# A change to a kernel

A Trainium2 kernel in raw Bass. Each change is traced through the code before it is run; then its result is given, and at the end why.

## The inputs

From the reference program:

~~~python
D_MODEL = 1024
BATCH = 1
SEQ = 512
DEPTH = 1
GRID_W = 64
CTX_LEN = 256
N_Q_HEADS = 8
N_KV_HEADS = 2
HEAD_DIM = 64
GROUP = N_Q_HEADS // N_KV_HEADS
ATTN_DIM = N_Q_HEADS * HEAD_DIM
KV_DIM = N_KV_HEADS * HEAD_DIM
CONV_DIM = D_MODEL - ATTN_DIM
MIX_DIM = ATTN_DIM + CONV_DIM
CONV_K = 3
OFF_K = ATTN_DIM
OFF_V = OFF_K + KV_DIM
OFF_B = OFF_V + KV_DIM
OFF_C = OFF_B + CONV_DIM
OFF_U = OFF_C + CONV_DIM
MIX_IN_DIM = OFF_U + CONV_DIM
D_FF = 2816
N_MOD = 9
ROPE_THETA = 10000.0
Q_BLOCK = 128
ATTN_SCALE = HEAD_DIM ** -0.5
EPS = 1e-6
CHUNK = 64
N_META = 16
DN_HEADS = 8
DN_DK = 128
DN_DV = 256
DN_CONV = 4
DN_QK = DN_HEADS * DN_DK
DN_V = DN_HEADS * DN_DV
SB_HEADS = 8
SB_DH = 128
SB_W = SB_HEADS * SB_DH
SB_BLOCK = 128
D_FF_2 = -(-8 * D_MODEL // (3 * 256)) * 256
PROJ_WIDTH = 2 * DN_QK + 2 * DN_V + 2 * DN_HEADS + 3 * SB_W + 2 * D_MODEL
RMS_EPS = 1e-6
L2_EPS = 1e-6
_drawn_inputs = setup_inputs
def setup_inputs(seed=0):
    out = dict(first_inputs(seed))
    for name, value in second_inputs(seed + 1).items():
        if name != "x":
            out[name + "_2"] = value
    return out
def setup_inputs(seed=0):
    import zlib
    import numpy as np
    out = dict(_drawn_inputs(seed))
    spreads = {}
    factors = {'norm_ffn1': 5.793,
     'q_norm': 8.0,
     'k_norm': 8.0,
     'attn_out_norm': 4.316,
     'conv_out_norm': 4.358,
     'norm_ffn2': 6.478,
     'norm_mix_gain_2': 4.062,
     'dn_out_norm_gain_2': 8.0,
     'sb_q_norm_gain_2': 27.492,
     'sb_k_norm_gain_2': 26.957,
     'norm_ffn_gain_2': 12.953}
    for name, (base, spread) in spreads.items():
        noise = np.random.default_rng([zlib.crc32(name.encode()), seed]).standard_normal(out[name].shape)
        drawn = base * np.exp(spread * noise) if base else spread * noise
        out[name] = __import__('jax').numpy.asarray(drawn.astype(out[name].dtype))
    for name, factor in factors.items():
        out[name] = (out[name] * factor).astype(out[name].dtype)
    return out
~~~

## The kernel

This version passes the check below. Parts that the changes do not touch are left out, as marked.

~~~python
from contextlib import ExitStack
import concourse.bass as bass
from concourse import mybir
BASE = 16512
TOP = 229344
P = 128
F32 = mybir.dt.float32
F32R = mybir.dt.float32r
ALU = mybir.AluOpType
ACT = mybir.ActivationFunctionType
AX = mybir.AxisListType
D = 1024
KT = 8
# ... lines 14 to 16 left out
T2 = 528
NH = 8
# ... lines 19 to 21 left out
EPS = 1e-6
SMALL = {}
# ... lines 24 to 30 left out
NSMALL = _at
CONST = {}
# ... lines 33 to 40 left out
def unit_plan():
    plan = []
    def ada(j):
        plan.extend(("w_ada", 8 * j + i, 8, False) for i in range(8))
    def ffn(n):
        for p, (f0, nf) in enumerate(FF_PARTS):
# ... lines 47 to 49 left out
            plan.extend((f"w_out{n}_{p}", o, nf, True) for o in range(KT))
# ... lines 51 to 55 left out
    ada(6)
    ada(7)
    plan.extend(("w_mix_in", i, 8, True) for i in range(19))
    ada(8)
    plan.extend(("w_mix_out", i, 8, True) for i in range(8))
    ffn(2)
    plan.append(("w_proj", 0, 8, True))
    dn = [[("w_proj", 1 + 6 * h + i, 8, True) for i in range(6)] for h in range(NH)]
# ... lines 64 to 73 stand in the diff
    plan += sb[1]
    for h in range(NH):
        nxt = sb[h + 2] if h + 2 < NH else []
        plan += nxt[:1] + (sbb[h - 1] if h else []) + nxt[1:]
    plan += sbb[NH - 1]
    plan += [("w_proj", 81 + i, 8, True) for i in range(8)]
# ... lines 80 to 85 stand in the diff
        self.ctx = ctx
        self.engines = {"pe": nc.tensor, "act": nc.scalar, "dve": nc.vector, "pool": nc.gpsimd, "sp": nc.sync}
        self.queue = {e: [] for e in self.engines}
        self.sem = {e: self.semaphore(f"s_{e}") for e in ("pe", "act", "dve", "pool")}
        self.count = {e: 0 for e in self.sem}
# ... lines 91 to 96 stand in the diff
        for tok in after:
            if tok is None:
                continue
            name, sem, value = tok
# ... lines 101 to 107 stand in the diff
        if not mark:
            self.queue[eng].append(instruction)
            return None
# ... lines 111 to 116 stand in the diff
    def dma(self, eng, out, in_, name_sem, after=()):
        name, sem = name_sem
# ... lines 119 to 147 stand in the diff
    def put(self, name, shape, dt=F32):
        n = 4
        for d in shape[1:]:
            n *= d
        t = self.nc.alloc_sbuf_tensor_at(name, shape, dt, offset=self.at)
        self.at += (n + 31) // 32 * 32
        assert self.at <= TOP, (name, self.at - TOP)
        return t
class Bank:
# ... lines 157 to 167 stand in the diff
class Weights:
    RAW = 4
    PARTS = 3
    AHEAD = 2
    def __init__(self, q, mem, dram, plan):
        self.q, self.dram, self.plan = q, dram, plan
        sb = lambda name, dt: mem.put(name, [P, 8, P], dt)
        self.raw = [sb(f"w_raw{i}", F32) for i in range(self.RAW)]
        self.hi = [sb(f"w_hi{i}", F32R) for i in range(self.PARTS)]
        self.lo = [sb(f"w_lo{i}", F32R) for i in range(self.PARTS)]
        self.sems = [(f"s_w{i}", q.semaphore(f"s_w{i}")) for i in range(self.RAW)]
        self.loaded = []
        self.raw_free = {}
        self.part_free = []
        self.split = {}
        self.n_split = 0
        self.n_unit = 0
        self.used = 0
        self.now = None
        self.lo_engine = "dve"
        self.pump()
    def pump(self):
        while len(self.loaded) < len(self.plan):
# ... lines 191 to 193 left out
            name, i, nt, _ = self.plan[n]
            s = n % self.RAW
            self.loaded.append(self.q.dma("sp", self.raw[s][:, 0:nt, :].rearrange("p a b -> p (a b)"),
                                          self.dram[name][i], self.sems[s], self.raw_free.get(n - self.RAW, ())))
    def split_next(self):
        n = self.n_split
        self.n_split += 1
        name, i, nt, parts = self.plan[n]
# ... lines 202 to 207 left out
        free = [self.part_free[m - self.PARTS]] if m >= self.PARTS else []
# ... lines 209 to 214 left out
    def next(self, key):
        n = self.n_unit
        self.n_unit += 1
        name, i, nt, parts = self.plan[n]
        assert (name, i) == key, (key, self.plan[n])
        while self.n_split < len(self.plan) and self.n_split <= n + self.AHEAD:
            if self.used - len(self.part_free) >= self.PARTS and self.plan[self.n_split][3]:
                break
            self.split_next()
        self.now = n
        if parts:
            return self.split[n]
        return self.raw[n % self.RAW][:, 0:nt, :], None, [self.loaded[n]]
    def release(self, tok):
        if self.plan[self.now][3]:
            self.part_free.append(tok)
# ... lines 231 to 236 stand in the diff
        owed += ratio
        while owed >= 1:
            owed -= 1
            if next(filler, "end") == "end":
                owed = -1e9
    for _ in filler:
        pass
def run(steps):
    while True:
        try:
            next(steps)
        except StopIteration as e:
            return e.value
def program(nc, ins, out):
    with ExitStack() as ctx:
# ... lines 252 to 254 left out
        for name, reg in (("pe", block.tensor), ("act", block.scalar), ("dve", block.vector),
                          ("pool", block.gpsimd), ("sp", block.sync)):
            def run(eng, name=name):
                for step in q.queue[name]:
                    step(eng)
# ... lines 260 to 262 left out
COLS2 = [(0, 264), (264, 264)]
def halves(ap, cols):
    if cols == COLS2:
        return ap.rearrange("p (a b) -> p a b", a=2)[:, :, 0:264]
    return ap[:, 0:sum(n for _, n in cols)]
def as_halves(ap, cols):
    return ap.rearrange("p (a b) -> p a b", a=2) if cols == COLS2 else ap
class Ops:
    def __init__(self, q, mem, ins):
        self.q = q
        self.small = mem.put("small", [P, NSMALL])
        self.const = mem.put("const", [P, NCONST])
        self.t_small = q.dma("act", self.small[:], ins["small"], ("s_load", q.semaphore("s_load")))
        self.t_const = q.dma("act", self.const[:], ins["const"], ("s_load2", q.semaphore("s_load2")))
    def sm(self, name, i=0, n=1, rows=(0, P)):
        a, _ = SMALL[name]
        return self.small[rows[0]:rows[1], a + i:a + i + n]
    def cs(self, name, r=P, n=P, i=0):
        a, _ = CONST[name]
        return self.const[0:r, a + i * P:a + i * P + n]
    def product_steps(self, key, xh, xl, cols, pool, ready):
        q = self.q
        wh, wl, t_w = self.W.next(key)
        b = pool.take()
        nt = wh.shape[1]
        tok = None
        for k in range(nt):
            after = [*(t_w if k == 0 else ()), *(b.free if k == 0 else ()),
                     ready[k] if isinstance(ready, list) else ready]
            for i, (c0, n) in enumerate(cols):
                for p, (w, x) in enumerate(((wh, xh), (wh, xl), (wl, xh))):
                    end = i == len(cols) - 1 and k == nt - 1 and p == 2
                    tok = q.mm(b.ap[:, i * 512:i * 512 + n], w[:, k, :], x[:, k, c0:c0 + n], k == 0 and p == 0,
# ... lines 296 to 302 stand in the diff
        return run(self.product_steps(*args))
    def parts(self, hi, lo, src, after=(), eng="dve"):
        t = self.q.copy(hi, src, after)
        return self.q.tt(lo, src, hi.bitcast(F32), ALU.subtract, [t, *after], eng=eng)
    def rstd(self, src, scale, eps, v, t, y, after):
        q = self.q
        a = q.ts(v, src, scale, eps, ALU.mult, ALU.add, after)
        b = q.act(t, v, ACT.Ln, [a])
        c = q.act(y, t, ACT.Exp, [b], scale=-0.5)
        q.stt(t, y, -0.5, v, ALU.mult, ALU.mult, [c])
        q.tt(t, t, y, ALU.mult)
        return a, q.stt(y, t, 1.5, y, ALU.add, ALU.mult)
class Stats:
    def __init__(self, o, acc, sq, cols):
        self.o, self.acc, self.sq, self.cols = o, acc, sq, cols
        self.n = 0
        self.free = [None, None]
        self.t = None
    def add(self, src, after):
# ... lines 322 to 329 left out
    def finish(self, pool, dim, v, t, y, after=()):
        q, cols = self.o.q, self.cols
        b = pool.take()
        for i, (c0, n) in enumerate(cols):
# ... lines 334 to 337 left out
        b.free = [f]
        return r
def build(q, ins, out):
    nc, ctx = q.nc, q.ctx
    ps = ctx.enter_context(nc.psum_tensor("ps", [P, 8, 512], F32))
    flat = ps[:].rearrange("p a b -> p (a b)")
    mem = Mem(nc, BASE)
    o = Ops(q, mem, ins)
    W = o.W = Weights(q, mem, ins, unit_plan())
    sm, cs = o.sm, o.cs
# ... lines 348 to 351 left out
    def load(name, dst, src, after=(), eng="act"):
        return q.dma(eng, dst, src, (name, q.semaphore(name)), after)
    def everyone():
        return [q.last(e) for e in q.sem]
    def barrier(*more):
        toks = everyone() + list(more)
        for eng in q.sem:
            q.wait(eng, toks)
# ... lines 360 to 369 left out
    mem = Mem(nc, low)
    mixc = mem.put("mixc", [P, 4, TX])
    att = mem.put("att", [P, 4, TX])
    mem = Mem(nc, high)
# ... lines 374 to 376 left out
    X = mem.put("X", [P, KT, T1])
# ... lines 378 to 381 left out
    def ada(j, pool):
        toks = []
        for u in range(2):
            b = pool.take()
            for v in range(4):
                w, _, t_w = W.next(("w_ada", 8 * j + 4 * u + v))
# ... lines 388 to 401 left out
        b.free = [q.tt(M[:, j, :, :], b.ap[:, 0:16].rearrange("p (a b) -> p a b", b=2), bias, ALU.add, [m])]
# ... lines 403 to 405 left out
    def modulate(X, y, r, groups, A, B, h, l, s):
        out_toks = []
        for k in range(KT):
            t = s[k % len(s)]
            before = [out_toks[k - len(s)]] if k >= len(s) else []
# ... lines 411 to 453 left out
    t_x = load("s_x", X[:].rearrange("p a b -> p (a b)"), ins["x"])
# ... lines 455 to 485 left out
    mem = Mem(nc, after_xn)
# ... lines 487 to 499 left out
    PT = [mem.put(f"PT{i}", [P, 6, TX]) for i in range(2)]
# ... lines 501 to 506 left out
        raw, v, w, y, sqv = (a[:, 0:T] for a in qkt)
        e = q.copy(raw, halves(b.ap, cols), [tok, q.last("dve"), q.last("pool")])
        b.free = [e]
        a = q.act(sqv, raw, ACT.Square, [e])
        b2 = pool.take()
        for i, (c0, n) in enumerate(cols):
            m = q.mm(b2.ap[:, c0:c0 + n], c1("ones64"), sqv[:, c0:c0 + n], True, True, [a, t_c1, *b2.free])
        f, r = o.rstd(b2.ap[:, 0:T], 1.0 / 64, EPS, v, w, y, [m])
        b2.free = [f]
# ... lines 516 to 522 left out
        b3.free = [x2]
# ... lines 524 to 527 left out
        b, tok = o.product(("w_mix_in", i), xh, xl, cols, pool, t)
# ... lines 529 to 535 left out
    b.free = [e]
    for half in range(2):
# ... lines 538 to 542 left out
        src = b.ap[:, 0:384].rearrange("p (a b) -> p a b", b=P)
# ... lines 544 to 553 left out
    for bb in pool.banks + poolo.banks + poolc.banks:
        bb.free = list(all_free)
# ... lines 556 to 574 left out
    def attention_steps():
        norm_tok, tr_tok, ev_tok = {}, {}, {}
        pv_tok = {}
        bo = None
# ... lines 579 to 594 left out
        def turn(n):
            h, qb, z = n // 4, n % 4, n % 2
            b = pool.take()
            for i in range(6):
                c0 = i * P if i < 3 else 512 + (i - 3) * P
                m = q.tr(b.ap[:, c0:c0 + P], pr[z][:, i * P:(i + 1) * P], cs("ident"), [norm_tok[n], *b.free],
                         mark=i == 5)
            tr_tok[n] = m
            src = b.ap.rearrange("p (a b) -> p a b", a=2)[:, :, 0:384].rearrange("p a (b c) -> p a b c", c=P)
            dst = PT[h % 2][:, :, qb * P:(qb + 1) * P].rearrange("p (a b) c -> p a b c", a=2)
# ... lines 605 to 607 left out
        def values(h):
            nonlocal bo
            pair, par, g = h // 2, h % 2, h // 4
            if par == 0:
                bo = poolo.take()
# ... lines 613 to 634 left out
    mem = Mem(nc, high)
# ... lines 636 to 650 left out
    for half, (src, gain) in enumerate(((mixc, "conv_out"), (att, "attn_out"))):
# ... lines 652 to 655 left out
        done = []
# ... lines 657 to 663 left out
        b, tok = o.product(("w_mix_out", k), mh, ml, COLSX, pool, t)
        b.free = [q.stt(XV[:, k, :], b.ap[:, 0:TX], M[:, 5, k, 0:1], XV[:, k, :], ALU.mult, ALU.add,
                        [tok, *t_h])]
# ... lines 667 to 672 left out
    r = st.finish(pool, D, tmx[0], tmx[1], tmx[4], [q.last("act")])
    st = Stats(o, tm[5], [tm[2], tm[3]], COLS2)
    for k in range(KT):
        m = q.stt(XV[:, k, :], XV[:, k, :], sm("final_norm", k), tmx[4], ALU.mult, ALU.mult, [r])
        st.add(H[:, k, :], [m])
    t_spill = load("s_hsp", h_spill, H[:], everyone(), "sp")
    r = st.finish(pool, D, tm[0], tm[1], tm[4], [q.last("act")])
    t_n = scaled(H, tm[4], r, "norm_mix2", Nh, Nl, [tm[0], tm[1], tm[2], tm[3]])
    barrier(t_spill)
# ... lines 682 to 687 stand in the diff
    stick(o, Mem(nc, after_n), Nh, Nl, acc, pool, chain)
    barrier()
    W.lo_engine = "dve"
    t_h = load("s_hback", H[:], h_spill, [t_spill, *everyone()], "sp")
    pool = pairs(0, 4)
    t = [o.parts(Nh[:, k, :], Nl[:, k, :], acc[:, k, :]) for k in range(KT)]
    st = Stats(o, tm[5], [tm[2], tm[3]], COLS2)
    for k in range(KT):
        b, tok = o.product(("w_o2", k), Nh, Nl, COLS2, pool, t)
        x = as_halves(H[:, k, :], COLS2)
        b.free = [q.tt(x, x, halves(b.ap, COLS2), ALU.add, [tok, t_h])]
        st.add(H[:, k, :], b.free)
    r = st.finish(pool, D, tm[0], tm[1], tm[4], [q.last("act")])
    t = scaled(H, tm[4], r, "norm_ffn_2", Nh, Nl, [tm[0], tm[1], tm[2], tm[3]])
    t = ffn("3", H, COLS2, None, Nh, Nl, hh, hl, None, pool, ([tm[0], tm[1]], [tm[2], tm[3]]), t, None)
    t = load("s_out", out, H[:, :, 16:T2], [t], "sp")
    q.wait("sp", [t])
def delta_net(o, mem, ins, hn_h, hn_l, t_n, acc, pool, chain):
    q, W, sm, cs = o.q, o.W, o.sm, o.cs
    WIDE = [(0, P, 4), (4, 16, 1)]
    GROUPS = [(0, P, 2), (2, P, 2), (4, 16, 1)]
    SIZES = [P] * 4 + [16]
    ha = lambda ap: as_halves(ap, COLS2)
# ... lines 711 to 735 stand in the diff
    t_z = q.do("pool", lambda e: e.memset(gbt[:], 0.0))
    b, tok = o.product(("w_proj", 0), hn_h, hn_l, COLS2, pool, t_n)
    za, ea, la = (rm[i][0:8, :] for i in range(3))
    eb = rm[3][32:40, :]
    q.ts(ha(za), halves(b.ap, COLS2)[0:8], sm("dt_bias", 0, 1, (0, 8)), None, ALU.add, None, [tok])
    q.stt(ea, za, -1.0, za, ALU.mult, ALU.max)
    f = q.ts(ha(eb), halves(b.ap, COLS2)[32:40], -1.0, None, ALU.mult, None)
    b.free = [f]
    t = q.act(ea, ea, ACT.Exp, [f], scale=-1.0)
    t = q.act(la, ea, ACT.Ln, [t], bias=1.0)
    q.act(eb, eb, ACT.Exp, [f])
    al = rm[4][0:8, 0:1]
    t = q.act(al, sm("a_log", 0, 1, (0, 8)), ACT.Exp)
    q.ts(za, za, 0.0, None, ALU.max, None)
    q.tt(za, za, la, ALU.add, [t])
    q.ts(za, za, al, -1.0, ALU.mult, ALU.mult)
    q.do("dve", lambda e: e.memset(ea, 1.0))
    for c, n in enumerate(SIZES):
        s = slice(c * P, c * P + n)
        q.do("dve", lambda e, s=s: e.tensor_tensor_scan(gbt[0:8, s], ea[:, s], za[:, s], 0.0, ALU.mult, ALU.add),
             [t_z])
    q.ts(eb, eb, 1.0, None, ALU.add, None)
    t_g = q.do("dve", lambda e: e.reciprocal(gbt[32:40, :], eb))
    b = pool.take()
    for c, n in enumerate(SIZES):
# ... lines 761 to 840 stand in the diff
                m2 = q.mm(b2.ap[0:n, c * n:(c + 1) * n], kf[:, cc], qf[:, cc], True, True, b2.free,
# ... lines 842 to 904 stand in the diff
                for c in range(C):
                    m = q.mm(b.ap[0:n, c * n:(c + 1) * n], Xm[0:n, c0 + c, 0:n], UT[0:n, 0, c0 + c, 0:n], True,
                             True, [t_x[c0], t_ut[c0], *b.free], mark=c == C - 1)
                if both:
# ... lines 909 to 915 stand in the diff
                else:
                    a = UT[0:n, 0, c0:c0 + C, 0:n]
                    d = b.ap[0:n, 0:C * n].rearrange("p (a b) -> p a b", b=n)
# ... lines 919 to 991 stand in the diff
                k8 = 4 * u + j
                b = pool.take()
                for i, (c0, n) in enumerate(COLS2):
                    for k in range(2):
                        for p, (w, x) in enumerate(((wh, oh), (wh, ol), (wl, oh))):
                            end = k == 1 and p == 2
                            tok = q.mm(b.ap[:, 512 * i:512 * i + n], w[:, 2 * j + k, :], x[:, k, c0:c0 + n],
                                       k == 0 and p == 0, end, [*t_w, t_in, *b.free], mark=end and i == 1)
# ... lines 1000 to 1024 stand in the diff
    ha = lambda ap: as_halves(ap, COLS2)
    accs = mem.put("accs", [P, KT, T2])
    rm = [mem.put(f"sr{i}", [P, T2])[:] for i in range(5)]
    Fs = [mem.put(f"sbf{s}", [P, 3, T2]) for s in range(2)]
    vts = [mem.put(f"vt{i}", [P, 5, P]) for i in range(2)]
    Zs = [mem.put(f"Z{i}", [P, 5, T2]) for i in range(2)]
    SPs = [mem.put(f"SP{i}", [P, 5, T2]) for i in range(2)]
    oh = mem.put("sbh", [P, 1, T2], F32R)
    ol = mem.put("sbl", [P, 1, T2], F32R)
    oc = mem.put("oc", [P, T2])
    ready, used = [None, None], [None, None]
    z_used = [None, None]
    t_o = [None]
    o_free = [None]
# ... lines 1039 to 1041 left out
            b, tok = yield from o.product_steps(("w_proj", base + k), hn_h, hn_l, COLS2, pool, None)
# ... lines 1043 to 1049 left out
    def project(h):
        s = h % 2
        for i in range(3):
            b, tok = yield from o.product_steps(("w_proj", 49 + 3 * h + i), hn_h, hn_l, COLS2, pool, None)
            dst = Fs[s][:, i, :]
# ... lines 1055 to 1077 left out
    def scores(h):
        s = h % 2
        qf, kf, vf = (Fs[s][:, i, :] for i in range(3))
        Z, SP, vt = Zs[s], SPs[s], vts[s]
        t_in = [ready[s], state["t"]]
        free = z_used[s]
        for c0, n, C in ((0, P, 4), (4, 16, 1)):
# ... lines 1085 to 1134 left out
        for c0, w in COLS2:
# ... lines 1136 to 1148 left out
        t_o[0] = state["oc"] = o.parts(oh[:, 0, :], ol[:, 0, :], oc[:], [e, o_free[0]])
        yield
    def branch(h, t_in):
        wh, wl, t_w = W.next(("w_bsb", h))
        for k in range(KT):
            b = pool.take()
            for i, (c0, n) in enumerate(COLS2):
                for p, (w, x) in enumerate(((wh, oh), (wh, ol), (wl, oh))):
                    tok = q.mm(b.ap[:, 512 * i:512 * i + n], w[:, k, :], x[:, 0, c0:c0 + n], p == 0, p == 2,
                               [*t_w, t_in, *b.free], mark=p == 2 and i == 1)
            a = ha(accs[:, k, :])
            if h == 0:
                b.free = [q.ts(a, halves(b.ap, COLS2), 1.0, None, ALU.mult, None, [tok])]
            else:
                b.free = [q.tt(a, a, halves(b.ap, COLS2), ALU.add, [tok])]
            if k % 2:
                yield
        W.release(tok)
        o_free[0] = tok
    def both(one, two):
        for _ in one:
# ... lines 1170 to 1177 left out
        def filler(h=h, t_prev=t_o[0]):
            p = project(h + 2) if h + 2 < NH else iter(())
            for _ in zip(range(8), p):
                yield
            if h:
                yield from branch(h - 1, t_prev)
            yield from p
# ... lines 1185 to 1193 left out
    def put(name, a, at=0):
        c[:, CONST[name][0] + at:CONST[name][0] + at + a.shape[1]] = a
# ... lines 1196 to 1212 left out
    tok = np.arange(TX)
    inv = (np.float32(10000.0) ** (-np.arange(16, dtype=np.float32) / np.float32(16))).astype(np.float32)
    row = (tok // 64).astype(np.float32)
    col = (tok % 64).astype(np.float32)
# ... lines 1217 to 1225 left out
def kernel(**inputs):
# ... lines 1227 to 1235 left out
    sm = np.zeros((P, NSMALL), np.float32)
    def put(name, v, rows=P):
        s, n = SMALL[name]
        sm[0:rows, s:s + n] = v
# ... lines 1240 to 1274 left out
        for base in (768, 1280, 1792):
# ... lines 1276 to 1287 left out
    a["w_proj"] = _tiles(np, np.concatenate(order, axis=1))
# ... lines 1289 to 1293 left out
    ins = {n: nc.dram_tensor("in_" + n, v.shape, F32, kind="ExternalInput").ap() for n, v in a.items()}
# ... lines 1295 to 1299 left out
~~~

## The check

Each version is built for the chip and then run in the instruction-level simulator with its race detector on. The run must end, and the outputs must be finite and agree with the reference within bounds. A version can fail by a data race, a semaphore race, a deadlock, NaN or inf, wrong values, a read of memory that it has not written, or a refusal by the build. The simulator fills memory that was never written with NaN and refuses most reads of bytes that still belong to an earlier tile. The race detector takes semaphore waits and drains, with what follows from them, as order. Queue order serves between TensorE's matmuls and transposes, except in the row-tile case below; on another engine it does not order a compute instruction's write after an earlier compute instruction's read, whatever the distance. It also counts as data races, when nothing orders them, two engines on one PSUM bank and 32-partition quadrant, reads included; two matmuls from different row tiles of one tiling mode into one bank and quadrant; and two Pool instructions in which different Q7 cores both read or both write the same 16 partitions, the cores being counted from each operand's start partition. A wait on an engine's compute instruction covers its earlier compute instructions. Most reads of SBUF or PSUM bytes last written under another tensor's name are refused, padding included.

## Change 1, to the kernel above

~~~diff
--- before.py
+++ after.py
@@ -64,10 +64,10 @@
     dnb = [[("w_bdn", 2 * h + i, 8, True) for i in range(2)] for h in range(NH)]
     sb = [[("w_proj", 49 + 3 * h + i, 8, True) for i in range(3)] for h in range(NH)]
     sbb = [[("w_bsb", h, 8, True)] for h in range(NH)]
-    plan += dn[0]
+    plan += dn[0][:4] + dn[1][:4]
     for h in range(NH):
-        nxt = dn[h + 1] if h + 1 < NH else []
-        plan += nxt[:3] + (dnb[h - 1] if h else []) + nxt[3:]
+        nxt = dn[h + 2] if h + 2 < NH else []
+        plan += nxt[:2] + (dnb[h - 1] if h else []) + nxt[2:4] + dn[h][4:]
     plan += dnb[NH - 1]
     plan += sb[0]
     plan += [("w_proj", 73 + i, 8, True) for i in range(8)]
@@ -80,6 +80,11 @@
     plan += [("w_o2", i, 8, True) for i in range(8)]
     ffn(3)
     return plan
+def width(ap):
+    n = 1
+    for d in ap.shape[1:]:
+        n *= d
+    return n
 class Queues:
     def __init__(self, nc, ctx):
         self.nc = nc
@@ -91,6 +96,9 @@
         self.seen = {e: {} for e in self.engines}
         self.dma_count = {}
         self.table = None
+        self.clock = {e: 0.0 for e in self.engines}
+        self.dma_clock = 0.0
+        self.done = {}
     def semaphore(self, name):
         return self.ctx.enter_context(self.nc.semaphore(name))
     def wait(self, eng, after):
@@ -101,7 +109,10 @@
             if self.seen[eng].get(name, 0) < value:
                 self.seen[eng][name] = value
                 self.queue[eng].append(lambda e, sem=sem, value=value: e.wait_ge(sem, value))
-    def do(self, eng, instruction, after=(), mark=True):
+    def when(self, after):
+        return max((self.done[t[0], t[2]] for t in after if t is not None), default=0.0)
+    def do(self, eng, instruction, after=(), mark=True, cost=300.0):
+        self.clock[eng] = max(self.clock[eng], self.when(after) + 60.0) + cost
         if eng != "pe" and self.count[eng]:
             self.wait(eng, [self.last(eng)])
         self.wait(eng, after)
@@ -111,6 +122,7 @@
         self.count[eng] += 1
         sem = self.sem[eng]
         self.queue[eng].append(lambda e: instruction(e).then_inc(sem, 1))
+        self.done[eng, self.count[eng]] = self.clock[eng]
         return self.last(eng)
     def last(self, eng):
         return (eng, self.sem[eng], self.count[eng])
@@ -119,29 +131,40 @@
         self.wait(eng, after)
         self.dma_count[name] = self.dma_count.get(name, 0) + 16
         self.queue[eng].append(lambda e: e.dma_start(out, in_).then_inc(sem, 16))
+        self.clock[eng] = max(self.clock[eng], self.when(after)) + 50.0
+        self.dma_clock = max(self.dma_clock, self.clock[eng]) + 1500.0
+        self.done[name, self.dma_count[name]] = self.dma_clock + 1500.0
         return (name, sem, self.dma_count[name])
     def act(self, out, in_, func, after=(), **kw):
+        cost = 0.83 * width(out) + 100.0
+        if func in (ACT.Exp, ACT.Ln, ACT.Silu, ACT.Sigmoid) and self.table not in ("exp", func):
+            cost += 1300.0
         if func in (ACT.Exp, ACT.Ln) and self.table != "exp":
             self.queue["act"].append(lambda e: e.preload_act_table_set("natural_log_exp_and_others"))
             self.table = "exp"
         elif func in (ACT.Silu, ACT.Sigmoid):
             self.table = func
-        return self.do("act", lambda e: e.activation(out, in_, func, **kw), after)
+        return self.do("act", lambda e: e.activation(out, in_, func, **kw), after, cost=cost)
     def copy(self, out, in_, after=()):
         return self.act(out, in_, ACT.Copy, after)
     def tt(self, out, a, b, op, after=(), eng="dve"):
-        return self.do(eng, lambda e: e.tensor_tensor(out, a, b, op), after)
+        return self.do(eng, lambda e: e.tensor_tensor(out, a, b, op), after,
+                       cost=(2.25 if eng == "pool" else 1.04) * width(out) + 70.0)
     def ts(self, out, a, s1, s2, op0, op1, after=(), eng="dve"):
         if s2 is None:
-            return self.do(eng, lambda e: e.tensor_scalar(out, a, s1, None, op0), after)
-        return self.do(eng, lambda e: e.tensor_scalar(out, a, s1, s2, op0, op1), after)
+            return self.do(eng, lambda e: e.tensor_scalar(out, a, s1, None, op0), after,
+                           cost=0.7 * width(out) + 70.0)
+        return self.do(eng, lambda e: e.tensor_scalar(out, a, s1, s2, op0, op1), after,
+                       cost=0.7 * width(out) + 70.0)
     def stt(self, out, a, s, b, op0, op1, after=()):
         return self.do("dve", lambda e: e.scalar_tensor_tensor(out=out, in0=a, scalar=s, in1=b, op0=op0, op1=op1),
-                       after)
+                       after, cost=1.04 * width(out) + 70.0)
     def mm(self, out, lhsT, rhs, start, stop, after=(), mark=True):
-        return self.do("pe", lambda e: e.matmul(out, lhsT, rhs, start=start, stop=stop), after, mark)
+        fast = lhsT.dtype == F32R
+        return self.do("pe", lambda e: e.matmul(out, lhsT, rhs, start=start, stop=stop), after, mark,
+                       cost=max(width(out) / 2.4, 107.0) if fast else max(1.68 * width(out), 107.0))
     def tr(self, out, in_, ident, after=(), mark=True):
-        return self.do("pe", lambda e: e.transpose(out, in_, ident), after, mark)
+        return self.do("pe", lambda e: e.transpose(out, in_, ident), after, mark, cost=109.0)
 class Mem:
     def __init__(self, nc, at):
         self.nc, self.at = nc, at
@@ -157,11 +180,18 @@
     def __init__(self, ap):
         self.ap = ap
         self.free = []
+        self.taken = 0
 class Pool:
-    def __init__(self, banks):
+    def __init__(self, banks, q=None):
         self.banks = banks
         self.n = 0
+        self.q = q
     def take(self):
+        if self.q is not None:
+            b = min(self.banks, key=lambda b: (self.q.when(b.free), b.taken))
+            self.n += 1
+            b.taken = self.n
+            return b
         b = self.banks[self.n % len(self.banks)]
         self.n += 1
         return b
@@ -231,6 +261,21 @@
         else:
             self.raw_free[self.now] = (tok,)
             self.pump()
+BLOCKED = "blocked"
+def weave(q, streams):
+    live = [[s, ()] for s in streams]
+    def advance(x):
+        x[1] = next(x[0], None)
+        if x[1] is None:
+            live.remove(x)
+    while live:
+        for x in [x for x in live if x[1] is BLOCKED]:
+            advance(x)
+        able = [x for x in live if x[1] is not BLOCKED]
+        assert able or not live
+        if able:
+            now = q.clock["pe"]
+            advance(min(able, key=lambda x: max(q.when(x[1]), now)))
 def drive(main, filler, ratio):
     owed = 0.0
     for _ in main:
@@ -296,7 +341,7 @@
                                k == nt - 1 and p == 2, after, mark=end)
                     after = ()
             if k < nt - 1:
-                yield
+                yield ()
         self.W.release(tok)
         return b, tok
     def product(self, *args):
@@ -682,6 +727,7 @@
     acc = Mem(nc, low).put("acc", [P, KT, T2])
     pool = pairs(0, 2)
     chain = singles(4, 8)
+    chain.q = q
     W.lo_engine = "pool"
     delta_net(o, Mem(nc, after_n), ins, Nh, Nl, t_n, acc, pool, chain)
     barrier()
@@ -711,25 +757,28 @@
     sel = mem.put("sel", [64, NH * P])
     t_sel = q.dma("sp", sel[:], ins["sel"], ("s_sel", q.semaphore("s_sel")), [q.last(e) for e in q.sem])
     gbt = mem.put("gbt", [64, T2])
-    gcol = mem.put("gcol", [P, 5, 40])
-    nb = mem.put("nb", [P, 5, 40])
+    gcol = mem.put("gcol", [P, 5, 16])
+    nb = mem.put("nb", [P, 5, 8])
     rm = [mem.put(f"r{i}", [P, T2])[:] for i in range(6)]
-    F = [mem.put(f"dnf{s}", [P, 6, T2]) for s in range(2)]
+    QK = [mem.put(f"qk{s}", [P, 2, T2]) for s in range(3)]
+    VV = [mem.put(f"vv{s}", [P, 2, T2]) for s in range(2)]
+    ZZ = mem.put("zz", [P, 2, T2])
     craw = mem.put("craw", [P, T2 + 3])
     gB = mem.put("gB", [P, T2])
     DT = mem.put("DT", [P, 5, P])
-    AT = mem.put("AT", [P, 5, P])
+    AT2 = [mem.put(f"AT{i}", [P, 5, P]) for i in range(2)]
     LT = mem.put("LT", [P, 5, P])
     LM = [mem.put(f"LM{i}", [P, 5, P]) for i in range(2)]
-    UT = mem.put("UT", [P, 2, 5, P])
+    UT2 = [mem.put(f"UT{i}", [P, 2, 5, P]) for i in range(2)]
     Xm = mem.put("Xm", [P, 5, P])
-    kd = mem.put("kd", [P, 5, P])
-    vb = mem.put("vb", [P, 5, 2 * P])
+    kd2 = [mem.put(f"kd{i}", [P, 5, P]) for i in range(2)]
+    vb2 = [mem.put(f"vb{i}", [P, 5, 2 * P]) for i in range(2)]
+    gl2 = [mem.put(f"gl{i}", [P, 4]) for i in range(2)]
     ekd = mem.put("ekd", [P, 5])
     S = mem.put("S", [P, 2 * P])
     R = mem.put("R", [P, 2 * P])
     V = mem.put("V", [P, 2 * P])
-    O = mem.put("O", [P, 2, T2])
+    O2 = [mem.put(f"O{i}", [P, 2, T2]) for i in range(2)]
     oh = mem.put("oh", [P, 2, T2], F32R)
     ol = mem.put("ol", [P, 2, T2], F32R)
     q.do("pool", lambda e: e.memset(craw[:], 0.0))
@@ -761,80 +810,112 @@
         m = q.tr(b.ap[0:n, 40 * c:40 * c + 40], gbt[0:40, c * P:c * P + n], cs("ident", 40, 40), [t_g, *b.free])
     for c0, n, C in WIDE:
         src = b.ap[0:n, 40 * c0:40 * (c0 + C)].rearrange("p (a b) -> p a b", b=40)
-        q.ts(gcol[0:n, c0:c0 + C, :], src, 1.0, None, ALU.mult, None, [m])
-        t_col = q.ts(nb[0:n, c0:c0 + C, :], src, -1.0, None, ALU.mult, None)
+        q.ts(gcol[0:n, c0:c0 + C, 0:8], src[:, :, 0:8], 1.0, None, ALU.mult, None, [m])
+        q.ts(gcol[0:n, c0:c0 + C, 8:16], src[:, :, 32:40], 1.0, None, ALU.mult, None)
+        t_col = q.ts(nb[0:n, c0:c0 + C, :], src[:, :, 32:40], -1.0, None, ALU.mult, None)
     b.free = [t_col]
-    ready = [None, None]
-    used = [None, None]
-    ones_in = [None]
-    def project(h):
-        s = h % 2
-        f6 = F[s]
-        for i in range(6):
-            b, tok = yield from o.product_steps(("w_proj", 1 + 6 * h + i), hn_h, hn_l, COLS2, pool, None)
-            dst = f6[:, i, :]
-            if i < 4:
-                e = q.copy(ha(craw[:, 3:T2 + 3]), halves(b.ap, COLS2), [tok, q.last("dve"), t_z])
+    qk_ready, v_ready, z_ready, prepped, scanned, normed, merged = ({} for _ in range(7))
+    last = {}
+    def project(h, tiles):
+        for i in tiles:
+            steps = o.product_steps(("w_proj", 1 + 6 * h + i), hn_h, hn_l, COLS2, pool, None)
+            while True:
+                try:
+                    next(steps)
+                except StopIteration as end:
+                    b, tok = end.value
+                    break
+                if late:
+                    late.pop(0)()
+                yield ()
+            while late:
+                late.pop(0)()
+            if i >= 4:
+                e = q.copy(ha(ZZ[:, i - 4, :]), halves(b.ap, COLS2), [tok, normed.get(h - 1)])
+                b.free = [e]
+                last["z", h] = e
+            else:
+                dst = QK[h % 3][:, i, :] if i < 2 else VV[h % 2][:, i - 2, :]
+                free = normed.get(h - 3) if i < 2 else prepped.get(h - 2)
+                e = q.copy(ha(craw[:, 3:T2 + 3]), halves(b.ap, COLS2), [tok, last.get("craw"), t_z])
                 b.free = [e]
                 name, base = (("conv_q", h), ("conv_k", h), ("conv_v", 2 * h), ("conv_v", 2 * h + 1))[i]
-                tiles = 16 if name == "conv_v" else 8
-                q.ts(dst, craw[:, 0:T2], sm(name, base), None, ALU.mult, None, [e, used[s]])
-                for j in range(1, 4):
-                    t = q.stt(dst, craw[:, j:j + T2], sm(name, j * tiles + base), dst, ALU.mult, ALU.add)
-            else:
-                b.free = [q.copy(ha(dst), halves(b.ap, COLS2), [tok, used[s]])]
-            yield
-        t = q.act(f6[:], f6[:], ACT.Silu, [t])
-        ready[s] = t
+                tiles_ = 16 if name == "conv_v" else 8
+                def tap(j, dst=dst, name=name, base=base, n=tiles_, e=e, free=free):
+                    if j == 0:
+                        t = q.ts(dst, craw[:, 0:T2], sm(name, base), None, ALU.mult, None, [e, free])
+                    else:
+                        t = q.stt(dst, craw[:, j:j + T2], sm(name, j * n + base), dst, ALU.mult, ALU.add)
+                    last["craw"] = t
+                late.extend(lambda j=j, tap=tap: tap(j) for j in range(4))
+            yield ()
+    def silu_z(h):
+        t = q.act(ZZ[:], ZZ[:], ACT.Silu, [last["z", h]])
+        z_ready[h] = t
+    def normalized(h):
+        qk, vv = QK[h % 3], VV[h % 2]
+        while late:
+            late.pop(0)()
+        t = q.act(qk[:], qk[:], ACT.Silu, [last["craw"]])
+        v_ready[h] = q.act(vv[:], vv[:], ACT.Silu)
         for i in range(2):
             sqv, v, w, y = rm[0], rm[1], rm[2], rm[5]
-            a = q.act(sqv, f6[:, i, :], ACT.Square, [t, q.last("dve"), ones_in[0]])
+            a = q.act(sqv, qk[:, i, :], ACT.Square, [t, last.get("ones")])
+            yield [a]
             b = pool.take()
             for j, (c0, n) in enumerate(COLS2):
                 m = q.mm(b.ap[:, 512 * j:512 * j + n], cs("ones"), sqv[:, c0:c0 + n], True, True, [a, *b.free])
-            ones_in[0] = m
+            last["ones"] = m
             f, r = o.rstd(halves(b.ap, COLS2), 1.0, EPS, ha(v), ha(w), ha(y), [m])
             b.free = [f]
-            ready[s] = q.stt(f6[:, i, :], f6[:, i, :], float(P) ** -0.5 if i == 0 else 1.0, y, ALU.mult,
-                             ALU.mult, [ready[s]])
-            yield
-    t_o = [None]
-    o_free = [None]
+            t_n2 = q.stt(qk[:, i, :], qk[:, i, :], float(P) ** -0.5 if i == 0 else 1.0, y, ALU.mult,
+                         ALU.mult, [t, r])
+        qk_ready[h] = t_n2
+        yield ()
+    late = []
     def tok3(ap, c0, n, C):
         return ap[:, c0 * P:c0 * P + C * n].rearrange("p (a b) -> p a b", b=n)
     def wide(ap, n, C):
         return ap.unsqueeze(1).broadcast_to([n, C, n])
-    def delta(h):
+    def prepare(h):
         s = h % 2
-        qf, kf, v0, v1 = (F[s][:, i, :] for i in range(4))
+        qf, kf = (QK[h % 3][:, i, :] for i in range(2))
+        v0, v1 = (VV[s][:, i, :] for i in range(2))
+        AT, UT, kd, vb, gl = AT2[s], UT2[s], kd2[s], vb2[s], gl2[s]
         bB = rm[3]
+        free = scanned.get(h - 2)
         for dst, r in ((gB[:], 0), (bB, 32)):
             for i, (c0, n) in enumerate(COLS2):
                 b = chain.take()
                 m = q.mm(b.ap[:, 0:n], sel[r:r + 8, h * P:(h + 1) * P], gbt[r:r + 8, c0:c0 + n], True, True,
                          [t_g, t_sel, *b.free])
-                t_b = q.copy(dst[:, c0:c0 + n], b.ap[:, 0:n], [m, q.last("dve"), q.last("pe")])
+                t_b = q.copy(dst[:, c0:c0 + n], b.ap[:, 0:n], [m, last.get("gB"), last.get("bB")])
                 b.free = [t_b]
-            yield
+            yield ()
         for c0, n, C in WIDE:
             g3 = tok3(gB[0:n, :], c0, n, C)
             col = gcol[0:n, c0:c0 + C, h:h + 1]
             dt = DT[0:n, c0:c0 + C, 0:n]
-            q.tt(dt, g3, col.broadcast_to([n, C, n]), ALU.subtract, [t_b, t_col])
+            q.tt(dt, g3, col.broadcast_to([n, C, n]), ALU.subtract, [t_b, t_col, free])
             t = q.ts(dt, dt, 0.0, None, ALU.min, None)
             t = q.act(dt, dt, ACT.Exp, [t])
             q.tt(ekd[0:n, c0:c0 + C].unsqueeze(2), g3[:, :, n - 1:n], col, ALU.subtract)
-            q.tt(dt, dt, wide(cs("incl", n, n), n, C), ALU.mult, [t])
-        t_e = q.last("dve")
-        yield
+            t_dt = q.tt(dt, dt, wide(cs("incl", n, n), n, C), ALU.mult, [t])
+        t_e = t_dt
         for c0, n, C in WIDE:
             t_kd = q.act(ekd[0:n, c0:c0 + C], ekd[0:n, c0:c0 + C], ACT.Exp, [t_e])
         t_eg = q.act(gB[:], gB[:], ACT.Exp, [t_e])
+        q.ts(gl[:].unsqueeze(2), tok3(gB[:], 0, P, 4)[:, :, P - 1:P], 1.0, None, ALU.mult, None, [t_eg])
+        while h not in qk_ready:
+            yield BLOCKED
+        t_in = qk_ready[h]
+        yield [t_in]
+        t_u = {}
         for c0, n, C in WIDE:
             b, b2 = chain.take(), chain.take()
             for c in range(C):
                 cc = slice((c0 + c) * P, (c0 + c) * P + n)
-                m = q.mm(b.ap[0:n, c * n:(c + 1) * n], kf[:, cc], kf[:, cc], True, True, [ready[s], *b.free],
+                m = q.mm(b.ap[0:n, c * n:(c + 1) * n], kf[:, cc], kf[:, cc], True, True, [t_in, *b.free],
                          mark=c == C - 1)
             for c in range(C):
                 cc = slice((c0 + c) * P, (c0 + c) * P + n)
@@ -842,63 +923,63 @@
                           mark=c == C - 1)
             dt, at, lt = (a[0:n, c0:c0 + C, 0:n] for a in (DT, AT, LT))
             v3 = lambda bb: bb.ap[0:n, 0:C * n].rearrange("p (a b) -> p a b", b=n)
-            b.free = [q.tt(lt, v3(b), dt, ALU.mult, [m])]
-            q.tt(lt, lt, tok3(bB[0:n, :], c0, n, C), ALU.mult)
+            b.free = [q.tt(lt, v3(b), dt, ALU.mult, [m, last.get("LT")])]
+            last["bB"] = q.tt(lt, lt, tok3(bB[0:n, :], c0, n, C), ALU.mult)
             q.tt(lt, lt, wide(cs("strict", n, n), n, C), ALU.mult)
             u = UT[0:n, 0, c0:c0 + C, 0:n]
             q.tt(u, lt, wide(cs("level", n, n, 0), n, C), ALU.mult)
-            t_u = q.tt(u, wide(cs("ident", n, n), n, C), u, ALU.subtract)
+            t_lt = q.tt(u, wide(cs("ident", n, n), n, C), u, ALU.subtract)
             b2.free = [q.tt(at, v3(b2), dt, ALU.mult, [m2])]
-            yield
-        t_lt = t_u
+        yield [t_lt]
         t_ut = {}
         for c0, n, C in GROUPS:
             b = chain.take()
             for c in range(C):
-                m = q.tr(b.ap[0:n, c * n:(c + 1) * n], UT[0:n, 0, c0 + c, 0:n], cs("ident", n, n), [t_u, *b.free],
+                m = q.tr(b.ap[0:n, c * n:(c + 1) * n], UT[0:n, 0, c0 + c, 0:n], cs("ident", n, n), [t_lt, *b.free],
                          mark=c == C - 1)
             t = q.copy(UT[0:n, 1, c0:c0 + C, 0:n], b.ap[0:n, 0:C * n].rearrange("p (a b) -> p a b", b=n), [m])
             b.free = [t]
             t_ut[c0] = t
-        yield
         turns = []
         def turn(src, dst, w, c0, n, C):
             b = chain.take()
             for c in range(C):
                 m = q.tr(b.ap[0:n, c * P:(c + 1) * P], src[:, (c0 + c) * P:(c0 + c) * P + n], cs("ident"),
-                         [ready[s], *b.free], mark=c == C - 1)
+                         [v_ready[h], *b.free], mark=c == C - 1)
             ps3 = b.ap[0:n, 0:C * P].rearrange("p (a b) -> p a b", b=P)
             if dst is kd:
                 col = ekd[0:n, c0:c0 + C].unsqueeze(2).broadcast_to([n, C, P])
             else:
-                col = gcol[0:n, c0:c0 + C, 32 + h:33 + h].broadcast_to([n, C, P])
+                col = gcol[0:n, c0:c0 + C, 8 + h:9 + h].broadcast_to([n, C, P])
             b.free = [q.tt(dst[0:n, c0:c0 + C, w:w + P], ps3, col, ALU.mult, [m, t_kd])]
         for src, dst, w in ((kf, kd, 0), (v0, vb, 0), (v1, vb, P)):
             for g in WIDE:
                 if not (dst is kd and g[1] == 16):
                     turns.append((src, dst, w, *g))
+        yield [t_ut[0]]
         lm_used = [None, None]
         x_used = {}
         for i in range(1, 7):
             todo = [g for g in GROUPS if g[1] > (1 << i)]
             lm = LM[i % 2]
-            t_lm = None
             for c0, n, C in [g for g in WIDE if g[1] > (1 << i)]:
                 t_lm = q.tt(lm[0:n, c0:c0 + C, 0:n], LT[0:n, c0:c0 + C, 0:n],
-                            wide(cs("level", n, n, i), n, C), ALU.mult, [t_lt, lm_used[i % 2]], eng="pool")
+                            wide(cs("level", n, n, i), n, C), ALU.mult,
+                            [t_lt, lm_used[i % 2], last.get(("LM", i % 2))], eng="pool")
+            last["LT"] = t_lm
             t_x = {}
             for c0, n, C in todo:
                 b = chain.take()
                 for c in range(C):
                     m = q.mm(b.ap[0:n, c * n:(c + 1) * n], lm[0:n, c0 + c, 0:n], UT[0:n, 1, c0 + c, 0:n], True,
                              True, [t_lm, t_ut[c0], *b.free], mark=c == C - 1)
-                lm_used[i % 2] = m
+                lm_used[i % 2] = last["LM", i % 2] = m
                 t_x[c0] = q.copy(Xm[0:n, c0:c0 + C, 0:n], b.ap[0:n, 0:C * n].rearrange("p (a b) -> p a b", b=n),
-                                 [m, x_used.get(c0)])
+                                 [m, x_used.get(c0), last.get("X")])
                 b.free = [t_x[c0]]
             if turns:
                 turn(*turns.pop(0))
-            yield
+            yield [t_x[0]]
             for c0, n, C in todo:
                 b = chain.take()
                 both = (2 << i) < n
@@ -909,7 +990,7 @@
                     for c in range(C):
                         m = q.mm(b.ap[0:n, (C + c) * n:(C + c + 1) * n], UT[0:n, 0, c0 + c, 0:n],
                                  Xm[0:n, c0 + c, 0:n], True, True, mark=c == C - 1)
-                x_used[c0] = m
+                x_used[c0] = last["X"] = m
                 if both:
                     a = UT[0:n, :, c0:c0 + C, 0:n]
                     d = b.ap[0:n, 0:2 * C * n].rearrange("p (x a b) -> p x a b", x=2, b=n)
@@ -919,73 +1000,88 @@
                 t_ut[c0] = q.tt(a, a, d, ALU.subtract, [m])
                 b.free = [t_ut[c0]]
             if i == 2:
-                t_q = q.tt(qf, qf, gB[:], ALU.mult, [t_eg])
-            yield
+                q.tt(qf, qf, gB[:], ALU.mult, [t_eg, m2])
+            if i < 6:
+                yield [t_ut[0]]
         while turns:
             turn(*turns.pop(0))
-        t_k = q.tt(kf, kf, gB[:], ALU.mult, [q.last("pe"), t_eg])
-        yield
-        t_s = None
-        m_s = None
+        prepped[h] = t = last["gB"] = q.tt(kf, kf, gB[:], ALU.mult, [q.last("pe"), t_eg])
+        yield ()
+    def scan(h):
+        s = h % 2
+        qf, kf = (QK[h % 3][:, i, :] for i in range(2))
+        AT, UT, kd, vb, gl, O = AT2[s], UT2[s], kd2[s], vb2[s], gl2[s], O2[s]
+        t_k = prepped[h]
         for c, n in enumerate(SIZES):
             cc = slice(c * P, c * P + n)
-            t_u = t_ut[{0: 0, 1: 0, 2: 2, 3: 2, 4: 4}[c]]
             if c:
                 b = chain.take()
                 m = q.mm(b.ap[0:n, 0:256], kf[:, cc], S[:], True, True, [t_k, t_s, *b.free])
-                t_r = q.stt(R[0:n, :], b.ap[0:n, 0:256], nb[0:n, c, 32 + h:33 + h], vb[0:n, c, :], ALU.mult,
+                t_r = q.stt(R[0:n, :], b.ap[0:n, 0:256], nb[0:n, c, h:h + 1], vb[0:n, c, :], ALU.mult,
                             ALU.add, [m])
                 b.free = [t_r]
                 rhs = R[0:n, :]
-                yield
+                yield [t_r]
             else:
                 rhs, t_r = vb[0:n, c, :], t_k
             b = chain.take()
-            m = q.mm(b.ap[0:n, 0:256], U_(UT, n, c), rhs, True, True, [t_r, t_u, *b.free])
+            m = q.mm(b.ap[0:n, 0:256], UT[0:n, 0, c, 0:n], rhs, True, True, [t_r, *b.free])
             t_v = q.copy(V[0:n, :], b.ap[0:n, 0:256], [m])
             b.free = [t_v]
+            yield [t_v]
             bo = chain.take()
-            if c:
-                yield
             if c < 4:
                 b = chain.take()
                 m2 = q.mm(b.ap[:, 0:256], kd[0:n, c, :], V[0:n, :], True, True, [t_v, *b.free])
             for x in range(2):
                 ob = bo.ap[:, x * P:x * P + n]
                 if c:
-                    q.mm(ob, S[:, x * P:(x + 1) * P], qf[:, cc], True, False, [t_q, t_s, *bo.free], mark=False)
+                    q.mm(ob, S[:, x * P:(x + 1) * P], qf[:, cc], True, False, [t_s, *bo.free], mark=False)
                 m = q.mm(ob, V[0:n, x * P:(x + 1) * P], AT[0:n, c, 0:n], c == 0, True, [t_v, *bo.free],
                          mark=x == 1)
             if c < 4:
                 if c:
-                    t_s = q.stt(S[:], S[:], gB[:, c * P + n - 1:c * P + n], b.ap[:, 0:256], ALU.mult, ALU.add,
-                                [m2, m])
+                    t_s = q.stt(S[:], S[:], gl[:, c:c + 1], b.ap[:, 0:256], ALU.mult, ALU.add, [m2, m])
                 else:
-                    t_s = q.ts(S[:], b.ap[:, 0:256], 1.0, None, ALU.mult, None, [m2])
+                    t_s = q.ts(S[:], b.ap[:, 0:256], 1.0, None, ALU.mult, None, [m2, last.get("S")])
                 b.free = [t_s]
-            t_o[0] = q.ts(O[:, :, cc], bo.ap[:, 0:2 * P].rearrange("p (a b) -> p a b", a=2)[:, :, 0:n], 1.0, None,
-                          ALU.mult, None, [m])
-            bo.free = [t_o[0]]
-            yield
-        bb = [chain.take(), chain.take()]
+            t_o = q.ts(O[:, :, cc], bo.ap[:, 0:2 * P].rearrange("p (a b) -> p a b", a=2)[:, :, 0:n], 1.0, None,
+                       ALU.mult, None, [m, normed.get(h - 2)])
+            bo.free = [t_o]
+            if c < 4:
+                yield [t_s]
+        last["S"] = m
+        last["O", h] = t_o
+        scanned[h] = m
+        yield ()
+    def norm(h):
+        qf, kf = (QK[h % 3][:, i, :] for i in range(2))
+        O, y = O2[h % 2], rm[4]
+        sqs = (qf, kf)
         for x in range(2):
-            a = q.act(rm[3 + x], O[:, x, :], ACT.Square, [t_o[0], q.last("pe")])
-            for i, (c0, n) in enumerate(COLS2):
-                m = q.mm(bb[i].ap[:, 0:n], cs("ones"), rm[3 + x][:, c0:c0 + n], x == 0, x == 1,
-                         [a, *bb[i].free])
-        yield
+            a = q.act(sqs[x], O[:, x, :], ACT.Square, [last["O", h], scanned[h]])
+        yield [a]
         for i, (c0, n) in enumerate(COLS2):
-            f, r = o.rstd(bb[i].ap[:, 0:n], 1.0 / 256, EPS, kf[:, c0:c0 + n], qf[:, c0:c0 + n],
-                          rm[4][:, c0:c0 + n], [m])
-            bb[i].free = [f]
-            yield
+            b = chain.take()
+            for x in range(2):
+                m = q.mm(b.ap[:, 0:n], cs("ones"), sqs[x][:, c0:c0 + n], x == 0, x == 1, [a, *b.free])
+            f, r = o.rstd(b.ap[:, 0:n], 1.0 / 256, EPS, kf[:, c0:c0 + n], qf[:, c0:c0 + n],
+                          y[:, c0:c0 + n], [m])
+            b.free = [f]
+            yield ()
         for x in range(2):
-            q.stt(O[:, x, :], O[:, x, :], sm("dn_gain", x), rm[4], ALU.mult, ALU.mult, [r])
-            w = q.tt(O[:, x, :], O[:, x, :], F[s][:, 4 + x, :], ALU.mult)
-            t_o[0] = o.parts(oh[:, x, :], ol[:, x, :], O[:, x, :], [w, o_free[0]])
-        used[s] = t_o[0]
-        yield
-    def branch(h, t_in, first):
+            q.stt(O[:, x, :], O[:, x, :], sm("dn_gain", x), y, ALU.mult, ALU.mult, [r])
+        last["gained"] = q.last("dve")
+        while h not in z_ready or (h and h - 1 not in merged):
+            yield BLOCKED
+        for x in range(2):
+            w = q.tt(O[:, x, :], O[:, x, :], ZZ[:, x, :], ALU.mult, [z_ready[h]])
+            t = o.parts(oh[:, x, :], ol[:, x, :], O[:, x, :], [w, merged.get(h - 1)])
+            yield ()
+        normed[h] = t
+        yield ()
+    def branch(h):
+        t_in = normed[h]
         for u in range(2):
             wh, wl, t_w = W.next(("w_bdn", 2 * h + u))
             for j in range(4):
@@ -1000,25 +1096,46 @@
                 if j == 3:
                     W.release(tok)
                 a = ha(acc[:, k8, :])
-                if first:
+                if h == 0:
                     b.free = [q.ts(a, halves(b.ap, COLS2), 1.0, None, ALU.mult, None, [tok])]
                 else:
                     b.free = [q.tt(a, a, halves(b.ap, COLS2), ALU.add, [tok])]
-                yield
-        o_free[0] = tok
-    run(project(0))
-    for h in range(NH):
-        def filler(h=h, t_prev=t_o[0]):
-            p = project(h + 1) if h + 1 < NH else iter(())
-            for _ in zip(range(24), p):
-                yield
+                if late:
+                    late.pop(0)()
+                yield ()
+        merged[h] = tok
+    def until(done, h):
+        while h >= 0 and h not in done:
+            yield BLOCKED
+        if h >= 0:
+            yield [done[h]]
+    def fills():
+        for h in range(2):
+            yield from project(h, range(4))
+            yield from normalized(h)
+        for h in range(NH):
+            if h + 2 < NH:
+                yield from until(normed, h - 1)
+                yield from project(h + 2, range(2))
             if h:
-                yield from branch(h - 1, t_prev, h == 1)
-            yield from p
-        drive(delta(h), filler(), 1.8)
-    run(branch(NH - 1, t_o[0], False))
-def U_(UT, n, c):
-    return UT[0:n, 0, c, 0:n]
+                yield from until(normed, h - 1)
+                yield from branch(h - 1)
+            if h + 2 < NH:
+                yield from until(prepped, h)
+                yield from project(h + 2, range(2, 4))
+            yield from until(normed, h - 1)
+            yield from project(h, range(4, 6))
+            silu_z(h)
+            if h + 2 < NH:
+                yield from normalized(h + 2)
+        yield from until(normed, NH - 1)
+        yield from branch(NH - 1)
+    def heads(part, *before):
+        for h in range(NH):
+            for done, back in before:
+                yield from until(done, h - back)
+            yield from part(h)
+    weave(q, [heads(scan, (prepped, 0)), heads(norm, (scanned, 0)), heads(prepare, (scanned, 2)), fills()])
 def stick(o, mem, hn_h, hn_l, acc, pool, chain):
     q, W, sm, cs = o.q, o.W, o.sm, o.cs
     SIZES = [P] * 4 + [16]
~~~

### Trace

1. The hunks in order.
 - `unit_plan`: order of `w_proj`/`w_bdn` units.
 - `width`, `clock`, `dma_clock`, `done`, `when`: build-time cost estimates.
 - `do`, `dma`, `act`, `tt`, `ts`, `stt`, `mm`, `tr`: pass costs; the emitted instructions are the same.
 - `Bank.taken`, `Pool.q`, `Pool.take`: bank choice by estimated free time.
 - `weave`: a scheduler over generators. `product_steps` now yields `()`.
 - `chain.q = q`: four single PSUM banks, 4 to 7, use the new choice.
 - `delta_net` buffers: `gcol` 16 columns, `nb` 8; `F` splits into `QK` (3), `VV` (2), `ZZ`; `AT`, `UT`, `kd`, `vb`, `gl`, `O` doubled.
 - `project`, `silu_z`, `normalized`, `prepare`, `scan`, `norm`, `branch`, `fills`, `heads` replace the old project/delta/branch loop.

2. Plan order. `plan` gives `dn[0][:4] + dn[1][:4]`, then per head `nxt[:2]`, `dnb[h-1]`, `nxt[2:4]`, `dn[h][4:]`. `fills` runs `project(0)` and `project(1)` with tiles 0-3. Trip h=0 takes tiles 0-1 and 2-3 of head 2, then 4-5 of head 0. Trip 3 takes head 5 tiles 0-1, branch(2), head 5 tiles 2-3, head 3 tiles 4-5. Trip 7 takes branch(6) and head 7 tiles 4-5, followed by branch(7). Each key matches, and only `fills` calls `W.next`.

3. Can `weave` lose a stream or trip its assert? A bare `yield` would give None and remove the stream. Every yield in the four streams carries `()`, a list or BLOCKED. Norm(h) needs `merged[h-1]` and `z_ready[h]`, both made by `fills` trip h, which needs only `normed[h-1]` and `prepped[h]`. Prepare(h) needs `scanned[h-2]` and `qk_ready[h]`, made in trip h-2 or the preamble. The graph is acyclic, and a wait always names an already emitted instruction, so the queues cannot form a cycle.

4. Space: `F` was 2·6·2112 = 25344 bytes; `QK`+`VV`+`ZZ` = 12672+8448+4224 = 25344. `gcol` and `nb` shrink by 1120. Doubling adds 2560 (`AT`), 5120 (`UT`), 2560 (`kd`), 5120 (`vb`), 4224 (`O`) and 64 for `gl`, net growth 18528. The whole region goes from 94016 to 112544 bytes. `after_n` comes from left-out lines, so the distance to `TOP` cannot be formed.

5. Columns. Gate rows 32-39 land in `gcol` 8-15, read as `8 + h`; `nb` 0-7 is read as `h`. The first row group is read as `h`. These agree.

6. Reuse of the SBUF buffers. `QK[(h+2)%3]` last served head h-1; `free = normed.get(h-3)` inside project(h+2) is `normed[h-1]`, present because `until(normed, h-1)` came first. `VV` waits on `prepped`, a Vector instruction that waited on `q.last("pe")`, so the `v0`/`v1` transposes are covered. `craw` is refilled only after `while late` has issued all taps, and the copy waits on `last["craw"]`. `qf` is scaled by `gB` with `m2` in its waits. The closures capture `dst`, `e`, `free` as defaults.

7. `norm` scratch: the Square writes into `qf` and `kf` wait on `scanned[h]`, a PE token later than every read of them. In `rstd`, `v` is `kf[:, c0:c0+n]`, overwritten after `m`, which covers the matmuls reading those columns. Closed.

8. Does `Pool.take` keep two live banks apart? The choice is `min(self.banks, key=lambda b: (self.q.when(b.free), b.taken))`. Taking a bank changes `taken` only; `b.free` keeps its old tokens until the caller assigns it after the evacuation is emitted. `taken` is only a tie-break. So if two takes follow with no assignment between them, the first bank still has the smallest `when`.

9. Hand run for prepare(0). The only chain users before it would be the other streams; scan and norm are blocked, and `fills` uses `chain` nowhere. If all four banks begin with equal free times, the tie-break serves. The `gB`/`bB` loops take one bank four times, each followed by `b.free = [t_b]`: banks 4, 5, 6, 7. The `done` times of four successive ScalarE copies increase strictly, since each adds at least 100 ns to `clock["act"]`. Bank 4 is now the earliest.

10. The next line is `b, b2 = chain.take(), chain.take()`. The first returns bank 4 and sets `taken = 5`. For the second, bank 4 still carries the first `t_b`, earlier than the tokens of 5, 6 and 7. It returns bank 4 again, so `b is b2`. If the initial banks had unequal tokens from left-out code, the four single takes would still leave distinct times at the minimum, since one engine's successive copies never tie, and the same result follows.

11. What is emitted for c0=0, n=128, C=4: four matmuls of `kf`·`kf` into columns 0-511 of the bank, the last giving `m`; then four of `kf`·`qf` into the same columns, waiting only on the old `b2.free`, the last giving `m2`. Vector then does `q.tt(lt, v3(b), dt, ALU.mult, [m, last.get("LT")])`. Its waits are `m`, no `LT` token at head 0, and its own last instruction. Nothing in them covers `m2`, and the `kf`·`qf` matmuls do not wait for this read.

12. Could another wait order them? PE queue order serves only between PE instructions. The Vector wait on `m` covers earlier PE work only. The Trainium skill's PSUM page says a TensorE write and a VectorE read of one bank and quadrant at once collide, whatever the columns. Here even the bytes are the same, and `LT` can receive the `kf`·`qf` product. The read and the write are unordered on every schedule.

13. Remaining places. `scan` has `bo = chain.take()` followed by `b = chain.take()` for c < 4, the same pattern: at c=0 the `kd`·`V` product and the output product share a bank, and `t_s` waits only on `m2` while the `bo` matmuls follow. `norm` takes one bank per column half and assigns `b.free` before the next take, so it is unaffected. `when` needs a `done` entry for each token; tokens from marked instructions have one, and a zero-count `q.last` depends on left-out lines.

14. Forecast: the double take in `prepare` puts two live products in one PSUM bank from head 0 on. The unordered Vector read against PE writes is certain, and the race detector meets it before any numbers are compared. A build refusal over space remains possible but is unsupported by printed lines; wrong values would be the secondary effect. A data race is expected.

Verdict before the run: it fails with a data race (chance of passing: 4 in 100).

### Result

The version failed with a data race.

~~~text
PsumBankConflict: PSUM bank conflict (core 0): DVE READ(ps) and the earlier PE WRITE(ps) both use PSUM bank 4, partitions 0-31, and nothing orders them: the earlier instruction is PE instruction #6337 and engine DVE is only synchronized with PE instructions through #6333.
Prior Instruction I-7053 :  PE Matmult out=[dt.float32@ps_set+2432:[[4096, 128], [1, 128]]] in=[dt.float32@qk0_122_set+384:[[1056, 128], [1, 128]], dt.float32@qk0_122_set+912:[[1056, 128], [1, 128]]] start_tensor_calc=True stop_tensor_calc=True tile_size=(128, 128) tile_position=(0, 0)  update:S[s_pe]++1
Current Instruction I-25025 : DVE TensorTensor wait:S[s_pe]>=362 out=[dt.float32@LT_133_set:[[640, 128], [1, 512]]] in=[dt.float32@ps_set+2048:[[4096, 128], [1, 512]], dt.float32@DT_130_set:[[640, 128], [1, 512]]] op=AluOpType.mult  update:S[s_dve]++1
~~~

## Trying a fix

Steps 10 to 12 found this. The Vector read of bank 4 waits for `s_pe` 362, PE #6333, the last `kf`·`kf` matmul; PE #6337 at `ps+2432` is the fourth `kf`·`qf` matmul. `take` must avoid banks still held, which also mends `bo`/`b` in `scan`.

~~~diff
--- before.py
+++ after.py
@@ -182,4 +182,5 @@
         self.free = []
         self.taken = 0
+        self.held = None
 class Pool:
     def __init__(self, banks, q=None):
@@ -189,5 +190,6 @@
     def take(self):
         if self.q is not None:
-            b = min(self.banks, key=lambda b: (self.q.when(b.free), b.taken))
+            b = min(self.banks, key=lambda b: (b.held is b.free, self.q.when(b.free), b.taken))
+            b.held = b.free
             self.n += 1
             b.taken = self.n
@@ -1136,5 +1138,6 @@
                 yield from until(done, h - back)
             yield from part(h)
-    weave(q, [heads(scan, (prepped, 0)), heads(norm, (scanned, 0)), heads(prepare, (scanned, 2)), fills()])
+    weave(q, [heads(scan, (prepped, 0), (normed, 2)), heads(norm, (scanned, 0)), heads(prepare, (scanned, 2)),
+              fills()])
 def stick(o, mem, hn_h, hn_l, acc, pool, chain):
     q, W, sm, cs = o.q, o.W, o.sm, o.cs
~~~

A bank stays held until its `free` becomes a new list, so paired takes differ; `delta_net` holds at most two of four. The added `(normed, 2)` makes `normed.get(h - 2)` real before `scan` rewrites `O2`, without a cycle, since `norm(h - 2)` never needs `scan(h)`. No space is added. The main risk is `stick`, whose left-out lines also take from `chain`; if all four were held, a bank would be shared. A pass is likely. Chance of passing: 85 in 100.

The patched version passed the check.

The run confirms the cure under this check; the patched version was not run on a chip. Paired takes get separate banks. It gives up the choice of a held bank and lets no `scan(h)` be emitted before `norm(h - 2)`. That second guard is not proven, since no run tested it alone. If all four banks were held, `take` would still share one, so an assert belongs there.

## Why change 1 failed

The rule that decides the case comes from the message and the Trainium skill's PSUM page: two engines on one bank and quadrant need an order. Before the change, `take` went round the four banks by `self.n`, so `b` and `b2` were always neighbours, not the same bank.

A chip would be harmed too. The page gives `PSUM_COLLISION` and wrong reads when the accesses overlap, and the second product can replace the first before it is read.

The trace in hindsight. Steps 8 to 12 decided it: the untouched `b.free`, the same bank chosen twice, and the Vector read waiting on `m` alone.

The byte totals of step 4 recount to 94016 and 112544.

Step 13 named a second site, `bo` and `b` in `scan`. No run reports it; the two takes there differ only if another bank ties on estimated free time. The patched version avoids it, since a held bank sorts last.

Steps 6 and 7 did not ask whether `normed.get(h - 2)` in `scan` has an entry yet. In the failing version nothing holds `scan(h)` back until that entry exists: `prepare(h)` needs `normalized(h)`, and trip h-2 of `fills` waits only for `normed[h - 3]` and `prepped[h - 2]`. Where the entry is missing, `get` gives None and adds no wait. The patched version does hold `scan(h)` back, though no run shows that the entry was missing.

Steps 4 and 13 left space and zero-count tokens open because of left-out lines. The failing version was built and ran far enough to report a race, which settles both.

To carry over. When a rotating bank pool becomes a choice by estimated free time, check that a take itself marks the bank as held or that each `free` is assigned before the next take, and hand-run every place that takes two banks before assigning either `free`.
